# A change to a kernel

A Trainium2 kernel in Tile. Each change is traced through the code before it is run; then its result is given, and at the end why.

## The inputs

From the reference program:

~~~python
D_MODEL = 1024
BATCH = 1
SEQ = 512
DEPTH = 1
HEAD_DIM = 64
FOX_HEADS = 8
FOX_WIDTH = FOX_HEADS * HEAD_DIM
DIFF_HEADS = 4
DIFF_QK_WIDTH = DIFF_HEADS * 2 * HEAD_DIM
DIFF_V_DIM = 2 * HEAD_DIM
DIFF_V_WIDTH = DIFF_HEADS * DIFF_V_DIM
IN_WIDTH = 3 * FOX_WIDTH + FOX_HEADS + 2 * DIFF_QK_WIDTH + DIFF_V_WIDTH + 2 * D_MODEL
MEM_LEN = 256
CROSS_HEADS = 4
CROSS_WIDTH = CROSS_HEADS * HEAD_DIM
N_GROUPS = 4
EXPERTS_PER_GROUP = 8
N_EXPERTS = N_GROUPS * EXPERTS_PER_GROUP
TOP_K = 2
D_FF_EXPERT = 512
MOE_BLOCK = 256
Q_BLOCK = 128
ROPE_THETA = 10000.0
NORM_EPS = 1e-6
SUBLN_EPS = 1e-5
FGATE_BIAS_INIT = 3.0
kernel_name = 'hybrid_fox_diffattn_hmoe_block'
~~~

The reference program's inputs, by name, type and shape:

~~~text
x: float32 [1, 512, 1024]
mem: float32 [1, 256, 1024]
positions: int32 [1, 512]
g_mix: float32 [1, 1024]
w_in: float32 [1, 1024, 5128]
b_fgate: float32 [1, 8]
w_branch_a: float32 [1, 512, 1024]
w_branch_b: float32 [1, 512, 1024]
w_out: float32 [1, 1024, 1024]
lambda_q1: float32 [1, 64]
lambda_k1: float32 [1, 64]
lambda_q2: float32 [1, 64]
lambda_k2: float32 [1, 64]
g_diff_sub: float32 [1, 128]
g_cross: float32 [1, 1024]
g_mem: float32 [1, 1024]
w_cq: float32 [1, 1024, 256]
w_ckv: float32 [1, 1024, 512]
w_co: float32 [1, 256, 1024]
g_ffn: float32 [1, 1024]
w_group: float32 [1, 1024, 4]
b_group: float32 [1, 4]
w_expert: float32 [1, 1024, 32]
b_expert: float32 [1, 32]
w_exp_gate: float32 [1, 32, 1024, 512]
w_exp_up: float32 [1, 32, 1024, 512]
w_exp_down: float32 [1, 32, 512, 1024]
g_final: float32 [1024]
~~~

## The kernel

This version passes the check below. Parts that the changes do not touch are left out, as marked.

~~~python
import math
from contextlib import ExitStack
from fractions import Fraction
import concourse.bass as bass
import concourse.tile as tile
from concourse import mybir
from concourse.bass import ds
from concourse._compat import with_exitstack
F32 = mybir.dt.float32
F32R = mybir.dt.float32r
BF = mybir.dt.bfloat16
I32 = mybir.dt.int32
AF = mybir.ActivationFunctionType
OP = mybir.AluOpType
AX = mybir.AxisListType
P = 128
D = 1024
S = 512
NT = S // P
# ... lines 20 to 22 left out
CAP = 64
# ... lines 24 to 40 left out
):
    nc = tc.nc
    V, A, PE, G = nc.vector, nc.scalar, nc.tensor, nc.gpsimd
    cp = ctx.enter_context(tc.tile_pool(name="cp", bufs=1))
    pgp = ctx.enter_context(tc.tile_pool(name="pgp", bufs=NPG))
    ps = ctx.enter_context(tc.tile_pool(name="ps", bufs=1, space=bass.MemoryType.PSUM))
# ... lines 47 to 51 left out
    def page(shape, dt, name):
        return pgp.tile(list(shape), dt, name=name, tag="pg")
    bufs = {"w": 7, "pt": 5, "xn": 3, "tiny": 32, "ld": NLD}
# ... lines 55 to 62 left out
    def bank(name, tag):
        return ps.tile([P, 512], F32, name=name, tag=tag, bufs={"a": 2, "s": 4, "y": 2}[tag])
# ... lines 65 to 67 left out
    X = [page([P, 2, D], F32, f"x{i}") for i in range(2)]
# ... lines 69 to 86 left out
    XT = [page([P, 2, KD, P], F32, f"xT{i}") for i in range(2)]
# ... lines 88 to 92 left out
    class Stream:
# ... lines 94 to 101 left out
        def load(self, upto):
            while self.loaded < min(upto, 2 * len(self.spec), self.done + self.ahead.get(self.loaded // 2, NLD)):
# ... lines 104 to 106 left out
                if i in self.land:
                    if j == 0:
                        self.land[i] = page([P, k, n], F32, f"wr{i}")
# ... lines 110 to 117 left out
        def split(self, upto):
            while self.done < min(upto, 2 * len(self.spec)):
                i, j = divmod(self.done, 2)
                self.load(self.done + 1)
                _, k, n = self.spec[i]
                if j == 0:
                    self.hl[i] = [self.new.get((i, u), page)([P, k, n], F32R, f"w{u}{i}") for u in "hl"]
# ... lines 125 to 142 left out
        V.tensor_tensor(lo, src, hi.bitcast(F32), op=OP.subtract)
# ... lines 144 to 174 left out
    V.tensor_scalar(identf, jp, 0.0, None, op0=OP.is_equal)
# ... lines 176 to 179 left out
    onesb = c2.tile([P, P], BF, name="onesb")
# ... lines 181 to 200 left out
        V.scalar_tensor_tensor(t, yf, v, yf, op0=OP.mult, op1=OP.mult)
        V.tensor_scalar(t, t, -0.5, 1.5, op0=OP.mult, op1=OP.add)
        y2 = tiny([P, 1], f"{name}_z") if y2 is None else y2
        V.tensor_tensor(y2, yf, t, op=OP.mult)
        return y2
    def rms_stat(src, name, pool=False, out=None):
        junk = work([P, D], BF, name + "_j")
        ss = tiny([P, 1], name + "_ss")
        A.activation(junk, src, AF.Square, accum_out=ss)
        ln = tiny([P, 1], name + "_ln")
        A.activation(ln, ss, AF.Ln, scale=1.0 / D, bias=epsd)
        r0 = tiny([P, 1], name + "_r0")
        A.activation(r0, ln, AF.Exp, scale=-0.5)
        v = tiny([P, 1], name + "_v")
        if not pool:
            V.tensor_scalar(v, ss, 1.0 / D, 1e-6, op0=OP.mult, op1=OP.add)
            return newton(r0, v, name, out)
        G.tensor_scalar(v, ss, 1.0 / D, 1e-6, op0=OP.mult, op1=OP.add)
        t, y = tiny([P, 1], name + "_t"), tiny([P, 1], name + "_z")
        G.tensor_tensor(t, r0, v, op=OP.mult)
        G.tensor_tensor(t, t, r0, op=OP.mult)
        G.tensor_scalar(t, t, -0.5, 1.5, op0=OP.mult, op1=OP.add)
        G.tensor_tensor(y, r0, t, op=OP.mult)
        return y
    def t4(dst, src, n=4):
        for j in range(n):
            PE.transpose(dst[:, j * P:(j + 1) * P], src[:, j * P:(j + 1) * P], identf)
    def mm3(o, lh, ll, rh, rl, first, last):
        PE.matmul(o, lh, rh, start=first, stop=False)
        PE.matmul(o, lh, rl, start=False, stop=False)
        PE.matmul(o, ll, rh, start=False, stop=last)
# ... lines 232 to 234 left out
    HH = [page([P, 4, S], F32R, f"hh{q}") for q in range(2)]
    HL = [page([P, 4, S], F32R, f"hl{q}") for q in range(2)]
    def hk(H, k, sl=slice(0, S)):
        return H[k // 4][:, k % 4, sl]
    fv = page([P, NT, 512], F32, "fv")
# ... lines 240 to 264 left out
    def h_stat():
        ss, ln, r0, v, w = (tiny([P, NT], f"nx_{n}") for n in "slrvw")
        for t in range(NT):
            junk = work([P, D], BF, f"nx{t}_j")
            if t < NT - 1:
                A.activation(junk, xt(t), AF.Square, accum_out=ss[:, t:t + 1])
            else:
                V.tensor_tensor_reduce(junk, xt(t), xt(t), 1.0, 0.0, OP.mult, OP.add, ss[:, t:t + 1])
        A.activation(ln, ss, AF.Ln, scale=1.0 / D, bias=epsd)
        A.activation(r0, ln, AF.Exp, scale=-0.5)
        V.tensor_scalar(v, ss, 1.0 / D, 1e-6, op0=OP.mult, op1=OP.add)
        V.tensor_tensor(w, r0, v, op=OP.mult)
        V.tensor_tensor(w, w, r0, op=OP.mult)
        V.tensor_scalar(w, w, -0.5, 1.5, op0=OP.mult, op1=OP.add)
        V.tensor_tensor(rT, r0, w, op=OP.mult)
    warm = bank("warm", "a")
    for i in range(14):
        PE.matmul(warm[:, 0:P], identf, identf, start=True, stop=True)
# ... lines 283 to 308 left out
    for k in range(KD):
        PE.matmul(pz[0:16, :], lg[:, k, :], hk(HH, k), start=(k == 0), stop=False)
        PE.matmul(pz[0:16, :], lg[:, k, :], hk(HL, k), start=False, stop=(k == KD - 1))
    pR = bank("pR", "y")
    for t in range(NT):
        PE.matmul(pR[:, t * P:(t + 1) * P], rT[:, t:t + 1].to_broadcast([P, P]), identf, start=True, stop=True)
# ... lines 315 to 320 left out
    def fox_unit(c, w, j):
        if c not in fqk:
            fqk[c] = [page([P, 2, 2, S], F32R, f"fqk{c}{u}") for u in "hl"]
# ... lines 324 to 333 left out
    for t in range(NT):
        PE.transpose(pzt[:, t * 16:t * 16 + 16], zT[:, t * P:(t + 1) * P], identf[0:16, 0:16])
# ... lines 336 to 348 left out
    V.scalar_tensor_tensor(logf, zf, 0.0, lna, op0=OP.min, op1=OP.subtract)
    trif = c1.tile([P, P], F32, name="trif")
    V.tensor_scalar(trif, jp, 0.0, None, op0=OP.is_ge)
    identb = c1.tile([P, P], BF, name="identb")
    V.tensor_scalar(identb, jp, 0.0, None, op0=OP.is_equal)
    maskb = c1.tile([P, P], BF, name="maskb")
    V.tensor_scalar(maskb, jp, 0.0, NEG, op0=OP.is_gt, op1=OP.mult)
    ltb = c2.tile([P, P], BF, name="ltb")
    V.tensor_scalar(ltb, jp, 0.0, None, op0=OP.is_ge)
# ... lines 358 to 364 left out
    V.tensor_tensor(sel8, jm, jm2, op=OP.add)
# ... lines 366 to 368 left out
    for u in range(NT):
        PE.matmul(pc[:, 8 * u:32], onesf if u else trif, logf[:, 0:NT - u].rearrange("p t c -> p (t c)"),
# ... lines 371 to 376 left out
    for t in range(NT):
        PE.transpose(pct[0:8, t * P:(t + 1) * P], cq[:, t, :], identf)
# ... lines 379 to 389 left out
    def rotary_angles():
        G.tensor_scalar(gcc, gcc, 0.125, None, op0=OP.mult)
        G.tensor_tensor(wr, wr, gfc[:, :, None].to_broadcast([P, KD, 36]), op=OP.mult)
        rot["sc"] = page([P, 16, P], F32, "rt")
# ... lines 394 to 459 left out
        V.scalar_tensor_tensor(lam, es[0], LAM0, es[1], op0=OP.add, op1=OP.subtract)
    YAH = page([P, 4, S], F32R, "yah")
    YAL = page([P, 4, S], F32R, "yal")
    def qk_mm(banks, rows, d, j, q0, n):
        for u, w in ((0, 0), (0, 1), (1, 0)):
            for o, r0 in zip(banks, rows):
                r = slice(r0, r0 + 64)
                PE.matmul(o[:, 0:n], d[u][r, 0, j, q0:q0 + P], d[w][r, 1, j, 0:n], start=(u + w == 0), stop=False)
    class Fox:
# ... lines 469 to 471 left out
        def prep(self):
            st = Fox.state[self.pr] = {"cb": big(f"cb{self.pr}", (P, 2, S))}
            for i in range(2):
                o = bank(f"cbp{self.pr}{i}", "s")
                h = 2 * self.pr + i
                PE.matmul(o, sel8[:, h:h + 1].to_broadcast([64, P]), cT, start=True, stop=True)
                A.activation(st["cb"][:, i, :], o, AF.Copy)
        def scores(self):
# ... lines 480 to 483 left out
            for i in range(2):
                PE.matmul(self.banks[i][:, b * P:n], identb, maskb, start=False, stop=True)
        def soft(self):
            pr, b, n = self.pr, self.b, self.n
            st = Fox.state[pr]
            self.p = [work([P, S], F32, f"S{pr}{b}{i}") for i in range(2)]
            mx = tiny([P, 2], f"mx{pr}{b}")
            for i in range(2):
                V.tensor_tensor_reduce(self.p[i][:, 0:n], self.banks[i][:, 0:n], st["cb"][:, i, 0:n], 1.0, -3.0e38,
# ... lines 493 to 502 left out
        def combine(self):
            ri = tiny([P, 2], f"ri{self.pr}{self.b}")
            V.reciprocal(ri, self.ls)
            for i in range(2):
                p = self.p[i][:, 0:self.n]
                V.tensor_scalar(p, p, ri[:, i:i + 1], None, op0=OP.mult)
# ... lines 509 to 518 left out
        def av(self):
            pr, b = self.pr, self.b
            st = Fox.state[pr]
            if b == 0:
                st["y"] = bank(f"yo{pr}", "y")
            for j in range(b + 1):
                for i in range(2):
                    h = 2 * pr + i
                    PE.matmul(st["y"][64 * i:64 * i + 64, b * P:(b + 1) * P], fv[:, j, h * 64:h * 64 + 64],
                              self.pt[i][:, j * P:(j + 1) * P], start=(b + j == 0), stop=(j == b),
                              skip_group_check=True)
            if b == NT - 1:
                return lambda: lambda: split(YAH[:, pr, :], YAL[:, pr, :], st["y"])
# ... lines 532 to 539 left out
    def rope_unit(g, w, j):
        if g not in dqk:
            dqk[g] = [page([P, 2, 2, S], F32R, f"dqk{g}{u}") for u in "hl"]
        h, l = (t[:, w, j] for t in dqk[g])
        nm = f"r{g}{w}{j}"
        def evac(j, o):
# ... lines 546 to 548 left out
            def rest():
                sw = bank(nm + "s", "a")
                PE.matmul(sw, swp, h, start=True, stop=False)
                PE.matmul(sw, swp, l, start=False, stop=True)
# ... lines 553 to 559 left out
    class Diff:
# ... lines 561 to 563 left out
        def scores(self):
# ... lines 565 to 569 left out
            for i in range(4):
                PE.matmul(self.banks[i][:, b * P:n], identb, maskb, start=False, stop=True)
# ... lines 572 to 585 left out
        def combine(self):
            g, b, n = self.g, self.b, self.n
            ri = tiny([P, 4], f"dr{g}{b}")
            V.reciprocal(ri, self.ls)
            rl = tiny([P, 4], f"dm{g}{b}")
            V.tensor_scalar(rl, ri, lam, None, op0=OP.mult)
            for u in range(2):
                p1, p2 = self.p[2 * u], self.p[2 * u + 1]
                V.tensor_scalar(p2[:, 0:n], p2[:, 0:n], rl[:, 2 * u + 1:2 * u + 2], None, op0=OP.mult)
                V.scalar_tensor_tensor(p1[:, 0:n], p1[:, 0:n], ri[:, 2 * u:2 * u + 1], p2[:, 0:n],
                                       op0=OP.mult, op1=OP.subtract)
# ... lines 597 to 606 left out
        def av(self):
# ... lines 608 to 611 left out
            for u in range(2):
                h = 2 * g + u
                for j in range(b + 1):
                    PE.matmul(yo[:, b % 2, u], self.pt[u][:, j * P:(j + 1) * P], dv[:, j, h * P:(h + 1) * P],
# ... lines 616 to 630 left out
        def finish(self):
            g, b = self.g, self.b
            pt = bank(f"tz{g}{b}", "a")
            for u in range(2):
                for hh in range(2):
                    PE.transpose(pt[:, (2 * hh + u) * P:(2 * hh + u + 1) * P], self.yn[:, 2 * u + hh, :], identf)
# ... lines 637 to 645 left out
    def mem_load():
        M["x"] = page([P, 2, D], F32, "mt")
        nc.sync.dma_start(M["x"], mem[0].rearrange("(t p) d -> p t d", p=P))
        M["g"] = gvec(g_mem, "gb_mem")
    def mem_stat():
        ss = tiny([P, 2], "nm_ss")
        for t in range(2):
            junk = work([P, D], BF, f"nm{t}_j")
            A.activation(junk, M["x"][:, t], AF.Square, accum_out=ss[:, t:t + 1])
# ... lines 655 to 658 left out
    def mem_trans(t):
        if t == 0:
            M["h"] = page([P, KD, MEM], F32R, "mth")
            M["l"] = page([P, KD, MEM], F32R, "mtl")
# ... lines 663 to 670 left out
    def kv_unit(i, j):
        if "k" not in M:
            M["k"] = page([P, 4, MEM], F32R, "kch")
# ... lines 674 to 700 left out
    def gate_unit(br_, c, j):
        key = (br_, c // 2)
        if key not in GT:
            GT[key] = page([P, 4, S], F32, f"g{br_}{c // 2}")
# ... lines 705 to 710 left out
    def branch_unit(br_, c, j):
# ... lines 712 to 716 left out
        def evac(between=None):
# ... lines 718 to 721 left out
            if not MH:
                for i in range(2):
                    MH[i] = page([P, KD, S // 2], F32R, f"mh{i}")
                    ML[i] = page([P, KD, S // 2], F32R, f"ml{i}")
# ... lines 726 to 781 left out
    its = [Fox(pr, b) for pr in range(4) for b in range(NT)] + [Diff(g, b) for g in range(2) for b in range(NT)]
# ... lines 783 to 787 left out
    prev = fin = done = rows = None
    W.lazy = True
    Fox(0, 0).prep()
    for n, it in enumerate(its):
# ... lines 792 to 799 left out
        fin2 = prev.av() if prev is not None else None
# ... lines 801 to 808 left out
        if n == 7:
            dv = page([P, NT, 512], F32, "dv")
        it.combine()
# ... lines 812 to 832 left out
        if n == 15:
            YB["h"] = page([P, 4, S], F32R, "ybh")
            YB["l"] = page([P, 4, S], F32R, "ybl")
        done, prev, fin = prev, it, fin2
# ... lines 837 to 840 left out
    fin2 = prev.av()
# ... lines 842 to 845 left out
    prev.scale()
# ... lines 847 to 849 left out
    while units:
# ... lines 851 to 856 left out
        if n == 4:
            X = [page([P, 2, D], F32, f"xr{i}") for i in range(2)]
# ... lines 859 to 865 left out
    bufs = {"w": 1, "tiny": 32, "q": 2, "qt": 1, "y": 2, "hT": 2, "R": NT}
# ... lines 867 to 869 left out
    def out_unit(t, c, *more):
# ... lines 871 to 876 left out
        for u in (t, *more):
            if more:
                out_part(o[u], u, wh, wl, KD - 1)
            xs = xt(u)[:, 256 * c:256 * c + 256]
            V.tensor_tensor(xs, o[u], xs, op=OP.add)
# ... lines 882 to 906 left out
    def cross_scores(t):
        CX["s", t] = banks = [bank(f"cs{t}{i}", "s") for i in range(2)]
        q, k = CX["qt", t], M["k"]
        for m in range(2):
            for u, w in ((0, 0), (0, 1), (1, 0)):
                for i in range(2):
                    r = slice(64 * i, 64 * i + 64)
                    PE.matmul(banks[i][:, m * MEM:(m + 1) * MEM], q[r, u, m], k[r, 2 * w + m], start=(m + u + w == 0),
# ... lines 915 to 942 left out
    def cross_av(t):
        yo = bank(f"cy{t}", "y")
        for m in range(2):
            for j in range(2):
                for i in range(2):
                    h = 2 * m + i
                    PE.matmul(yo[64 * i:64 * i + 64, m * P:m * P + P], M["v"][:, j, h * 64:h * 64 + 64],
# ... lines 950 to 953 left out
    def cross_out(t):
        wh, wl = W.hl[c_co]
        y = CX["yT", t]
        for c in range(2):
# ... lines 958 to 960 left out
            xs = xt(t)[:, sl]
            V.tensor_tensor(xs, o, xs, op=OP.add)
    L = cp.tile([P, NT, 36], F32, name="L")
    def ffn_split(t):
        if t % 2 == 0:
            for u in "hl":
                CX[u, t // 2] = page([P, 2, D], F32R, f"hn{u}{t // 2}")
# ... lines 968 to 970 left out
        V.scalar_tensor_tensor(l, xt(t), r, h.bitcast(F32), op0=OP.mult, op1=OP.subtract)
# ... lines 972 to 979 left out
    def router(t):
        hT = CX["hT", t]
        o = bank(f"lg{t}", "yyaa"[t])
        for k in range(KD):
            PE.matmul(o[0:36, 0:P], wr[:, k], hT[:, k], start=(k == 0), stop=(k == KD - 1))
# ... lines 985 to 987 left out
    def router_t(t):
        o = bank(f"lgt{t}", "yyaa"[t])
        PE.transpose(o[:, 0:36], CX["lT", t], identf[0:36, 0:36])
        V.scalar_tensor_tensor(L[:, t], o[:, 0:36], CX["nf", t], br, op0=OP.mult, op1=OP.add)
    def iota(shape, pattern, base, mult, name, pool=cp):
# ... lines 993 to 1003 left out
    identr = cp.tile([NE, NE], BF, name="identr")
    G.tensor_copy(identr, identf[0:NE, 0:NE])
    Mb = cp.tile([P, NT, NE], BF, name="Mb")
# ... lines 1007 to 1022 left out
        def compare(out, v, k, op, by=None):
# ... lines 1024 to 1047 left out
    def ranks(t):
        if t == 0:
            CX["pr"] = bank("pr", "y")
        for u in range(t + 1):
            PE.matmul(CX["pr"][:, t * NE:(t + 1) * NE], ltb if u == t else onesb, Mb[:, u], start=(t == 0),
# ... lines 1053 to 1059 left out
    def gather(q, kb, t, o, first):
        for u in "hl":
            PE.matmul(o, CX[u, t // 2][:, t % 2, kb * P:(kb + 1) * P], GQ[q][:, t].rearrange("p e s -> p (e s)"),
# ... lines 1063 to 1117 left out
    for step in """T0 N0 U20 Q0 U21 K0 T1 N1 U30 U22 W Q1 S0 M0 K1 U23 U31 N2 T2 S1 P0 Q2 M1 U32 A0 U33 K2 T3 O0 N3 S2
        M2 Q3 P1 X0 K3 F0 A1 S3 M3 P2 R0 O1 L0 P3 F1 z0.0 A2 X1 z0.1 z0.2 z0.3 z0.4
        z0.5 A3 z0.6 z0.7 z0.8 O2 z0.9 z0.10 z0.11 E E E E R1 z0.12 z0.13 H0 X2 F2 L1 r0 O3 o0 z1.0 z1.1 H1 z1.2 z1.3
# ... lines 1121 to 1126 left out
        elif f == "E":
            EX.load(page)
# ... lines 1129 to 1141 left out
    for n in range(len(EX.pool), RING):
        EX.load(page2 if 10 <= n < 10 + NPG2 else page)
    pr = CX["pr"]
    for u in range(NT):
        PE.matmul(pr[:, NT * NE:NT * NE + NE], onesb, Mb[:, u], start=False, stop=(u == NT - 1),
# ... lines 1147 to 1162 left out
        V.tensor_reduce(gw, ge, axis=AX.X, op=OP.add)
# ... lines 1164 to 1166 left out
        V.scalar_tensor_tensor(gw, ex, 1.0, gw, op0=OP.add, op1=OP.mult)
        V.reciprocal(gw, gw)
        V.tensor_tensor(ex, gw, ex, op=OP.mult)
# ... lines 1170 to 1172 left out
        V.tensor_tensor(ws[0], ws[0], ws[1], op=OP.add)
        split(whl[:, :, :, 0], whl[:, :, :, 1], ws[0])
    WS = {}
    mA = mt([P, 5, 256], "A", F32, 1)
    def gather_out(q, kb, o):
        if kb == 0:
            XG[q] = page([P, KD, QUAD * CAP], F32, "xg")
# ... lines 1180 to 1196 left out
        V.tensor_tensor(off, a, n, op=OP.subtract)
# ... lines 1198 to 1202 left out
        V.tensor_tensor(b, off, a, op=OP.subtract)
# ... lines 1204 to 1212 left out
        V.tensor_tensor(rk, rk, zz, op=OP.add)
        V.tensor_tensor(n, n, b, op=OP.add)
# ... lines 1215 to 1227 left out
    def run_gather(r, kb):
# ... lines 1229 to 1232 left out
        for t in range(NT):
            for u in "hl":
                PE.matmul(o, CX[u, t // 2][:, t % 2, kb * P:(kb + 1) * P], CX["G", r][:, t, 0:n],
                          start=(t == 0 and u == "h"), stop=(t == NT - 1 and u == "l"))
        A.activation(CG[0][:, kb, 0:n], o, AF.Copy, scale=gfc[:, kb:kb + 1])
    def windows(p):
        q, qi = divmod(p, 2)
        XG[q] = XG[0]
        for a in range(2):
# ... lines 1242 to 1244 left out
            s0 = (2 * qi + a) * CAP
            A.activation(XG[0][:, :, s0:s0 + CAP], CG[0][:, :, ds(w, CAP)], AF.Copy)
    def slot_weights(q):
        o = bank("ws", "s")
        for i in range(2):
            for t in range(NT):
                PE.matmul(o[:, 4 * i:4 * i + 4], GQ[q][:, t, 2 * i:2 * i + 2].rearrange("p e s -> p (e s)"),
# ... lines 1252 to 1258 left out
    def gate_up(gu, xg, w, i):
        for j in range(2):
            for f in range(2):
                PE.matmul(gu[64 * f:64 * f + 64, :], xg(2 * i + j), w[:, :, j, 256 * f:256 * f + 256],
# ... lines 1263 to 1275 left out
    def down(hT, w, f, y, js=(0, 1)):
        for j in js:
            for a in range(len(hT)):
                PE.matmul(y[j][64 * a:64 * a + 64, :], hT[a][:, f % 2, f // 2], w(a, f)[:, j, f % 2],
                          start=(f == 0), stop=(f == 3))
    def down_out(y, ws, rows, y2=None, js=(0, 1)):
        y2 = y2 or mt([P, 2, 2, FF], "Y", F32R, 1)
        yh, yl = y2[:, 0], y2[:, 1]
        for j in js:
            A.activation(yh[rows, j], y[j][rows], AF.Copy, scale=ws)
            V.scalar_tensor_tensor(yl[rows, j], y[j][rows], ws, yh[rows, j].bitcast(F32), op0=OP.mult, op1=OP.subtract)
        return yh[rows], yl[rows]
    at = xt
    def combine(y, oh, t):
        banks = [bank(f"cb{j}", "s") for j in range(2)]
        for u in range(2):
            for j in range(2):
                PE.matmul(banks[j], oh[:, t * P:(t + 1) * P], y[u][:, j], start=(u == 0), stop=(u == 1))
        for j in range(2):
            sl = slice(512 * j, 512 * j + 512)
            xs = at(t)[:, sl]
            V.tensor_tensor(xs, banks[j], xs, op=OP.add)
    rkT = mA[0:NE, 3].bitcast(BF)
    def slots_t(p):
        o = bank("oh", "s")
        for a in range(2):
            PE.matmul(o[64 * a:64 * a + 64, :], identr[:, 2 * p + a:2 * p + a + 1].to_broadcast([NE, CAP]), rkT,
                      start=True, stop=True)
        oh = mt([P, S], "ohT", F32R, 1)
        V.tensor_scalar(oh, o, slot_p, None, op0=OP.is_equal)
        return oh
    def ranks_t():
        prt = bank("prt", "y")
        for t in range(NT):
            PE.transpose(prt[0:NE, t * P:(t + 1) * P], rk[:, t], identf)
        A.activation(rkT, prt[0:NE, :], AF.Copy)
    def overflow():
        spare = NPG2 - sum(EX.pool[n] is page2 for n in range(6 * NE - 4, 6 * NE))
        mreg = nc.values_load(cnti[0:1, NE:NE + 1], min_val=0, max_val=2 * S)
        with tc.If(mreg > CAP):
            with tc.For_i(0, NE, 1) as e:
                ce = nc.values_load(cnti[0:1, ds(e, 1)], min_val=0, max_val=2 * S)
                with tc.If(ce > CAP):
                    pages = [EX.fetch(page2 if i < spare else page, e, i) for i in range(6)]
                    sa = page([P, 1024], F32, "sa")
                    so = page([P, 1024], F32R, "oho")
                    oh = so[0:CAP, 256:768]
                    yo = page([P, 2, 2, FF], F32R, "yo")
                    sb = sa[:, 0:16]
                    rke, wse = sb[:, 0:NT], sb[0:CAP, 4:5]
                    V.tensor_copy(rke, rk[:, :, ds(e, 1)].rearrange("p t o -> p (t o)"))
                    wte = so[:, 768:776].rearrange("p (t u) -> p t u", u=2)
                    V.tensor_copy(wte, whl[:, :, ds(e, 1)].rearrange("p t o u -> p t (o u)"))
                    with tc.For_i(1, 2 * S // CAP, 1) as c:
                        with tc.If(ce > c * CAP):
                            V.tensor_scalar(rke, rke, -float(CAP), None, op0=OP.add)
                            g = so[:, 0:256].rearrange("p (t s) -> p t s", t=NT)
                            V.tensor_tensor(g, rke[:, :, None].to_broadcast([P, NT, CAP]),
                                            slot_f[:, None, :].to_broadcast([P, NT, CAP]), op=OP.is_equal)
                            xg = sa[:, 256:768].rearrange("p (k s) -> p k s", k=KD)
                            for kb in range(KD):
                                o = bank("gao", "s")[:, 0:CAP]
                                for t in range(NT):
                                    for u in "hl":
                                        PE.matmul(o, CX[u, t // 2][:, t % 2, kb * P:(kb + 1) * P], g[:, t],
                                                  start=(t == 0 and u == "h"), stop=(t == NT - 1 and u == "l"))
                                V.tensor_scalar(xg[:, kb], o, gfc[:, kb:kb + 1], None, op0=OP.mult)
                            ow = bank("wso", "s")
                            for t in range(NT):
                                PE.matmul(ow[0:CAP, 0:2], g[:, t], wte[:, t], start=(t == 0), stop=(t == NT - 1))
                            V.tensor_reduce(wse, ow[0:CAP, 0:2], axis=AX.X, op=OP.add)
                            po = bank("poh", "s")
                            for t in range(NT):
                                PE.transpose(po[0:CAP, t * P:(t + 1) * P], g[:, t].bitcast(F32), identf)
                            V.tensor_copy(oh, po[0:CAP, :])
                            gu = bank("guo", "a")
                            for i in range(4):
                                gate_up(gu, lambda k: xg[:, k], pages[i], i)
                            hT = [hidden_t(silu_mul(gu, sa[:, 768:1024], sa[:, 768:1024]), slot4(sa[:, 256:512]))]
                            y = [bank(f"ydo{j}", "a") for j in range(2)]
                            for f in range(4):
                                down(hT, lambda a, f: pages[4 + f // 2], f, y)
                            y = down_out(y, wse, slice(0, CAP), yo)
                            for t in range(NT):
                                combine(y, oh, t)
    xb = {}
    def x_bank(t):
        xb[t] = b = bank(f"xb{t}", "assy"[t])
        PE.matmul(b, identf, at(t)[:, 512:], start=True, stop=False)
    def first_rows(i):
        if i == 0:
            gather0(NT - 1, 0)
        if i < 3:
            gather0(NT - 1, i + 1)
        for i in [0, 1] if i == 0 else [i + 1] if i < 3 else []:
            for j in range(2):
                gather_out(0, 2 * i + j, CX["g0"][i][:, 256 * j:256 * j + 256])
    places()
    prev, ahead = None, 0
    for p in range(NE // 2):
        q, qi = divmod(p, 2)
        more = q + 1 < NE // QUAD
        final = not more and qi == 1
        h = []
        for a in range(2):
            e = 2 * p + a
            sl = slice((2 * qi + a) * CAP, (2 * qi + a + 1) * CAP)
            gu = bank(f"gu{e}", "a")
            for i in range(4):
                if e == 0:
# ... lines 1386 to 1393 stand in the diff
            if a == 0 and p in (1, 5, 9):
                for t in range(NT):
                    run_onehot((1, 5, 9).index(p), t)
                    if p == 1:
                        onehot(1, t)
            if a == 0 and more and qi == 0 and p > 0:
                for t in range(NT):
                    onehot(q + 1, t)
            if a == 0 and p == NE // 2 - 2:
                gfin = gq.tile([P, D], F32, name="gfin", tag="G")
                nc.sync.dma_start(gfin, bcast(g_final, D))
        hT = [hidden_t(h[0], slot4(mA[:, 1]))]
        if p == 0:
            slot_weights(0)
            ranks_t()
# ... lines 1409 to 1416 stand in the diff
                hT.append(hidden_t(h[1], slot4(mA[:, 2])))
        if late:
            slot_weights(q + 1)
        if 1 <= p < NE // 2 - 1 and run is None:
            windows(p + 1)
        oh = slots_t(p)
        y = [bank(f"yd{j}", "y") for j in range(2)]
        if final:
            break
        for f in range(4):
            down(hT, lambda a, f: EX.pages[2 * p + a, 4 + f // 2], f, y)
            if f % 2 == 1:
                EX.used(12 * p + 8 + f // 2 * 2, 12 * p + 9 + f // 2 * 2)
        prev = (down_out(y, WS[p], slice(0, P)), oh)
        ahead = 0
        if run is not None:
            for kb in range(KD):
                run_gather(run, kb)
            windows(p + 1)
            for ahead in range(2):
                combine(*prev, ahead)
            ahead = 2
    ov = out[0].rearrange("(t p) d -> p t d", p=P)
    junk = page([P, 512], BF, "junk")
    st = mt([P, 8, NT], "st", bufs=1)
    y2 = mt([P, 2, 2, FF], "Y", F32R, 1)
    def down_half(j, fs=range(4)):
        for f in fs:
            down(hT, lambda a, f: EX.pages[2 * p + a, 4 + f // 2], f, y, (j,))
    def rows(o, t, j, first):
        for u in range(2):
            PE.matmul(o, oh[:, t * P:(t + 1) * P], y2[:, u, j], start=first and u == 0, stop=(u == 1))
    def half_sum(t):
        b = bank(f"cl{t}", "sass"[t])
        rows(b, t, 0, True)
        xs = at(t)[:, 0:512]
        V.tensor_tensor(xs, b, xs, op=OP.add)
    def half_stat(t):
        xs = at(t)[:, 0:512]
        A.activation(junk, xs, AF.Square, accum_out=st[:, 0, t:t + 1])
    def half_gain(t):
        xs = at(t)[:, 0:512]
        V.tensor_tensor(xs, xs, gfin[:, 0:512], op=OP.mult)
    def last(t):
        rows(xb[t], t, 1, False)
        A.activation(junk, xb[t], AF.Square, accum_out=st[:, 1, t:t + 1])
    def mean(t):
        s0, s1, q, v = (st[:, i, t:t + 2] for i in range(4))
        V.tensor_scalar(q, s0, 1.0 / D, 1e-6, op0=OP.mult, op1=OP.add)
        V.scalar_tensor_tensor(v, s1, 1.0 / D, q, op0=OP.mult, op1=OP.add)
    def root(t):
        v, ln, r0 = (st[:, i, t:t + 2] for i in range(3, 6))
        A.activation(ln, v, AF.Ln)
# ... lines 1470 to 1479 stand in the diff
        A.activation(xo[:, 0:512], at(t)[:, 0:512], AF.Copy, scale=r)
        V.scalar_tensor_tensor(xo[:, 512:], xb[t], r, gfin[:, 512:], op0=OP.mult, op1=OP.mult)
        for sl in (slice(0, 512), slice(512, D)):
            nc.sync.dma_start(ov[:, t, sl], xo[:, sl])
    down_half(0)
    down_out(y, WS[p], slice(0, P), y2, (0,))
    down_half(1, (0, 1))
    overflow()
    A.preload_act_table_set("natural_log_exp_and_others")
    for t in range(2):
        half_sum(t)
        half_stat(t)
    x_bank(0)
    down_half(1, (2, 3))
    half_gain(0)
    half_gain(1)
    down_out(y, WS[p], slice(0, P), y2, (1,))
    for t in range(2, NT):
        half_sum(t)
        half_stat(t)
    x_bank(1)
    last(0)
    half_gain(2)
    last(1)
    x_bank(2)
    mean(0)
    last(2)
    root(0)
    x_bank(3)
    last(3)
    half_gain(3)
    factor(0)
    norm(0)
    mean(2)
    root(2)
    norm(1)
    factor(2)
    norm(2)
    norm(3)
_INV_FREQ = (
    1.0, 0.7498942017555237, 0.5623413324356079, 0.4216965138912201,
    0.3162277638912201, 0.23713737726211548, 0.17782793939113617, 0.1333521455526352,
    0.10000000149011612, 0.0749894231557846, 0.05623413249850273, 0.04216964915394783,
    0.03162277489900589, 0.023713737726211548, 0.017782794311642647, 0.013335213996469975,
    0.009999999776482582, 0.007498942315578461, 0.005623413249850273, 0.0042169648222625256,
    0.003162277629598975, 0.0023713738191872835, 0.0017782794311642647, 0.0013335214462131262,
    0.0010000000474974513, 0.0007498941849917173, 0.000562341301701963, 0.0004216965171508491,
    0.0003162277571391314, 0.00023713737027719617, 0.00017782794020604342, 0.0001333521504420787,
)
_INS = ['x', 'mem', 'w_branch_a', 'w_branch_b', 'w_out', 'g_mem', 'w_cq', 'w_ckv', 'w_co', 'x_t', 'w_inp', 'small_g', 'small_a', 'small_b', 'small_c', 'g_final',
        'w_gu', 'w_dn']
_OUTS = [((1, 512, 1024), 'float32')]
def kernel(**inputs):
    import numpy as _np
    import concourse.bacc as _bacc
    import concourse.tile as _tile
    from concourse import mybir as _mybir
    from concourse.bass_utils import run_bass_kernel_spmd as _run
    nc = _bacc.Bacc("TRN2", target_bir_lowering=False, num_devices=1, dynamic_dma_scratch_size=1024)
    arrays, args = {}, []
    given = {n: _np.asarray(a) for n, a in inputs.items()}
    given["x_t"] = given["x"][0].reshape(NT, P, KD, P).transpose(0, 3, 2, 1).reshape(NT, P, KD * P)
    w = given["w_in"][0]
    w2 = _np.concatenate([w[:, :1536], w[:, 1544:]], axis=1)
    given["w_inp"] = w2.reshape(KD, P, 20, 256).transpose(2, 1, 0, 3).reshape(20, P, KD * 256)
    def cols(v):
        return v.reshape(-1, P).T
    def rows(v):
        return _np.broadcast_to(v.reshape(1, -1), (P, v.size))
    def tiles(v):
        return v.reshape(KD, P, -1).transpose(1, 0, 2).reshape(P, -1)
    pos = cols(given["positions"].reshape(-1).astype(_np.int32)).copy().view(_np.float32)
    small = [_np.zeros((P, 8), _np.float32), cols(given["g_cross"]), rows(given["b_fgate"]),
             rows(_np.array(_INV_FREQ, dtype=_np.float32))]
    small += [rows(given[n]) for n in ("lambda_q1", "lambda_k1", "lambda_q2", "lambda_k2")]
    small += [tiles(w[:, 1536:1544]), cols(given["g_diff_sub"]), pos, _np.zeros((P, 28), _np.float32)]
    given["small_g"] = cols(given["g_mix"])
    given["small_a"] = _np.concatenate(small, axis=1)
    given["small_b"] = _np.concatenate([tiles(_np.concatenate([given["w_group"][0], given["w_expert"][0]], axis=1)),
                                        rows(given["b_group"]), rows(given["b_expert"])], axis=1)
    given["small_c"] = cols(given["g_ffn"])
    gate, up, down = (_np.asarray(inputs[n])[0] for n in ("w_exp_gate", "w_exp_up", "w_exp_down"))
    gu = _np.stack([w.reshape(NE, 4, 2, P, FF) for w in (gate, up)], axis=2)
    given["w_gu"] = gu.transpose(0, 1, 4, 2, 3, 5).reshape(NE, 4, P, 4 * FF)
    given["w_dn"] = down.reshape(NE, 2, 2, P, 2, FF).transpose(0, 1, 3, 4, 2, 5).reshape(NE, 2, P, 4 * FF)
    for name in _INS:
        a = _np.ascontiguousarray(given[name])
        arrays[f"in_{name}_dram"] = a
        args.append(nc.dram_tensor(f"in_{name}_dram", a.shape, _mybir.dt.from_np(a.dtype), kind="ExternalInput").ap())
    for i, (shape, dtype) in enumerate(_OUTS):
        dt = _mybir.dt.from_np(_np.dtype(dtype))
        args.append(nc.dram_tensor(f"out_{i}_dram", shape, dt, kind="ExternalOutput").ap())
    with _tile.TileContext(nc) as tc:
        tile_hybrid_block(tc, *args)
    r = _run(nc, [arrays], core_ids=[0])
    got = tuple(r.results[0][f"out_{i}_dram"] for i in range(len(_OUTS)))
    return got[0]
~~~

## The check

Each version is built for the chip and then run in the instruction-level simulator with its race detector on. The run must end, and the outputs must be finite and agree with the reference within bounds. A version can fail by a data race, a semaphore race, a deadlock, NaN or inf, wrong values, a read of memory that it has not written, or a refusal by the build. The simulator fills memory that was never written with NaN and refuses most reads of bytes that still belong to an earlier tile. Tile gives a tile its slot at its first write; tiles of one tag take their slots in the order in which the code first writes them, while other ready work may be reordered; a deadlock over slots is found when the kernel is built.

## Change 1, to the kernel above

~~~diff
--- before.py
+++ after.py
@@ -1386,8 +1386,8 @@
                     first_rows(i)
                 gate_up(gu, lambda k: XG[q][:, k, sl], EX.pages[e, i], i)
                 EX.used(12 * p + 4 * a + i)
-                if final and a == 0 and i >= 2:
-                    combine(*prev, i - 2)
+                if final and (a, i) in ((0, 2), (0, 3), (1, 0)):
+                    combine(*prev, 2 if a else i - 2)
             if e == 0:
                 weights()
             h.append(silu_mul(gu, mA[:, 4 * a], mA[:, 4 * a]))
@@ -1409,8 +1409,8 @@
         late = more and qi == 1
         run = {i // 2 - 1: r for r, (i, _) in enumerate(RUNS)}.get(p)
         for t in range(NT):
-            if final and t < 2:
-                combine(*prev, 2 + t)
+            if final and t == 0:
+                combine(*prev, 3)
             elif prev is not None and not final and ahead + t < NT:
                 combine(*prev, ahead + t)
             if t == 1:
@@ -1470,10 +1470,9 @@
         A.activation(r0, ln, AF.Exp, scale=-0.5)
     def factor(t):
         v, _, r0, w, r = (st[:, i, t:t + 2] for i in range(3, 8))
-        V.tensor_tensor(w, r0, v, op=OP.mult)
-        V.tensor_tensor(w, w, r0, op=OP.mult)
-        V.tensor_scalar(w, w, -0.5, 1.5, op0=OP.mult, op1=OP.add)
-        V.tensor_tensor(r, r0, w, op=OP.mult)
+        V.scalar_tensor_tensor(w, r0, -0.5, r0, op0=OP.mult, op1=OP.mult)
+        V.tensor_tensor(w, w, v, op=OP.mult)
+        V.scalar_tensor_tensor(r, w, 1.5, r0, op0=OP.add, op1=OP.mult)
     def norm(t):
         r = st[:, 7, t:t + 1]
         xo = page([P, D], F32, "xo")
~~~

### Trace

1. Hunks in order.
 - Hunk 1, in the `for i in range(4)` loop under `for a in range(2)`: the final pass now calls `combine(*prev, ...)` at (a, i) = (0, 2), (0, 3) and (1, 0). `combine` touches two PSUM banks of tag "s" (`bufs` 4), the tiles in `prev` (Y and ohT) and `at(t)`.
 - Hunk 2, in the `for t in range(NT)` loop after `hT = [hidden_t(h[0], ...)]`: the final pass calls `combine(*prev, 3)` at t = 0 only.
 - Hunk 3, in `factor`: four VectorE instructions on columns of `st` become three. No new tile, tag or shape.

2. Coverage of row tiles: is every t from 0 to 3 added exactly once in the final pass?
 - Index expression `2 if a else i - 2`: (0, 2) gives 0, (0, 3) gives 1, (1, 0) gives 2. Pairs such as (0, 0), (1, 2) and (1, 3) are not in the tuple.
 - The later loop at t = 0 gives 3. At t = 1, 2, 3 the first condition is false and control reaches `elif prev is not None and not final and ahead + t < NT`, which `not final` makes false.
 - The set is {0, 1, 2, 3}, each once. The old code gave 0 and 1 in the `i` loop, then 2 and 3 from `2 + t`. The sets are equal.
 - For a middle pass, say p = 5, `final` is false, so hunk 1 does nothing and the `elif` applies as before. For p = 0, `prev` is None and neither branch fires.

3. Is `prev` still intact at all four calls? It holds `(down_out(y, WS[p], slice(0, P)), oh)` from the pass before.
 - `down_out` takes a Y tile with one buffer. The next Y tile in the printed code is `y2 = mt([P, 2, 2, FF], "Y", F32R, 1)` after the loop's `break`, first written by `down_out(y, WS[p], slice(0, P), y2, (0,))`.
 - `oh` comes from `slots_t`, tag "ohT", one buffer. The next `slots_t(p)` stands after the t loop, hence after `combine(*prev, 3)` in code.
 - All four reads are therefore written before the next writer of either slot. The move makes the t = 2 reads earlier, and none later. Tile adds the wait of the next writer on these readers. This suspicion is closed by the position of `oh = slots_t(p)`.

4. Is there a slot cycle on tag "s"? Each `combine` first writes two of the four banks.
 - Calls 0 and 1 fill four banks. Call 2, at (1, 0), needs the banks of call 0, which are free after its two `V.tensor_tensor(xs, banks[j], xs, op=OP.add)`.
 - Those adds need only the four matmuls of call 0 and `xs`. They stand earlier on VectorE than anything of a = 1.
 - Between call 1 and call 2 the code has `silu_mul(gu, mA[:, 4 * a], ...)` for a = 0, whose body is left out. Its printed arguments are the completed a = 0 `gu` and `mA`. It needs no result of call 2.
 - The PE order around call 2 is `gate_up` of a = 1, i = 0, then the combine matmuls, then `gate_up` i = 1. The `gu` of e + 1 takes the second bank of tag "a", so it does not hang on "s".
 - Call 3 follows `hidden_t(h[0], ...)`, whose body is left out, and takes banks that earlier calls free. The adds of calls 1 and 2 depend on nothing later. Whatever bank `hidden_t` takes, its work has inputs that are all written before call 3, so no cycle is visible.

5. Does a combine in the middle of the `gu` accumulation upset the written bits? At (1, 0) the group in the `gu` bank is open. The Trainium skill's PSUM page says that a first matmul's clear covers its own 2 KiB bank in the quadrants written, and only that bank. `banks[j]` are separate "s" tiles of `[P, 512]` F32, a whole bank each, so `start=(u == 0)` there leaves the bits of `gu` alone. The old code already opened a combine inside `gu` at (0, 2), but the closing fact is the bank separation. Reads of `banks[j]` by VectorE while PE writes `gu` are on different banks, so no collision arises.

6. Do the moved adds meet another access to `at(t)`? Row tile 2 is read and written by VectorE at (1, 0). The later readers, such as the overflow `combine`, `half_sum(2)` and `x_bank(2)`, are all after in code, and Tile orders read after write. The same holds for row tile 3, whose add moved from t = 1 to t = 0.

7. What of the work beside call 3 in the t loop? At t = 1 the printed lines reach `hT.append(hidden_t(h[1], slot4(mA[:, 2])))`. It now comes after call 3 instead of between other calls' neighbours. It writes `mA[:, 2]`, while `combine` touches no `mA`. `oh` compares against `rkT`, which is `mA[0:NE, 3]`, and is untouched here.

8. `factor` by algebra. Slices are `st[:, i, t:t + 2]` for i from 3 to 7: v = 3, ln = 4, r0 = 5, w = 6, r = 7.
 - Old: w = r0·v, then w·r0, then -0.5·w + 1.5, then r = r0·w. So r = r0(1.5 − 0.5·v·r0²).
 - New: `scalar_tensor_tensor(w, r0, -0.5, r0, mult, mult)` gives −0.5·r0². `tensor_tensor(w, w, v)` gives −0.5·v·r0². `scalar_tensor_tensor(r, w, 1.5, r0, add, mult)` gives (w + 1.5)·r0.
 - The argument order is (out, in0, scalar, in1), as in the mean step `v = s1 / D + q`. The values agree up to rounding, since the factor of −0.5 is exact.

9. Who writes the operands before `factor`? v is written by `mean(t)`, r0 by `root(t)`. The calls run `mean(0)`, `root(0)`, `factor(0)`, and `mean(2)`, `root(2)`, `factor(2)`. w is written by the first new instruction before the second reads it. r at index 7 is written before `norm` reads `st[:, 7, t:t + 1]`: `factor(0)` fills columns 0 and 1 for `norm(0)` and `norm(1)`, `factor(2)` fills 2 and 3.

10. Legality of the new operands. All are SBUF, F32, `[P, 2]`, starting at partition 0. The Trainium skill's VectorE page names a hang for two SBUF inputs starting in different quadrants; here both start in quadrant 0. In-place `w` covers identical elements with two inputs, so no 2-port mode shifts halves. Same-engine reads after writes of w need a semaphore, which Tile places.

11. Weighing. Coverage, slot order, bits and algebra all close on printed lines; the unseen bodies of `silu_mul` and `hidden_t` are the residual doubt. The riskiest new access is the combine at (1, 0), inside the open `gu` group and reusing "s" banks; it is closed by the earlier VectorE adds of call 0 and by the separate banks. The forecast is that this version passes.

Verdict before the run: it passes the check (chance of passing: 95 in 100).

### Result

The version passed the check.

## Why change 1 passed

A near version deadlocked:

~~~text
DeadlockException: Deadlock detected!
Tile gao_7941 (needed by I-7871, BassTileConditionalBlock from kernel.py::1315) is waiting for a slot of tag 's' of pool 'ps' (bufs=4); only 2 of that tag's slots are held (by xb0_7767, xb1_7778), but this control-flow block can't start until as many are free as its body uses.
If the tiles on a line above must be live at the same time, raise bufs= for their tag or give some of them another tag.
  line 1580, in kernel: with _tile.TileContext(nc) as tc:
~~~

From that version to this one (the hunks that bear on the fault; 2 others are left out):

~~~diff
--- before.py
+++ after.py
@@ -1360,13 +1360,4 @@
                                 combine(y, oh, t)
     xb = {}
-    def keep(y, oh, t):
-        xb[t] = bank(f"xb{t}", "s")
-        o = bank(f"cb{t}", "s")
-        for u in range(2):
-            PE.matmul(xb[t], oh[:, t * P:(t + 1) * P], y[u][:, 1], start=(u == 0), stop=False)
-        for u in range(2):
-            PE.matmul(o, oh[:, t * P:(t + 1) * P], y[u][:, 0], start=(u == 0), stop=(u == 1))
-        xs = at(t)[:, 0:512]
-        V.tensor_tensor(xs, o, xs, op=OP.add)
     def x_bank(t):
         xb[t] = b = bank(f"xb{t}", "assy"[t])
@@ -1396,8 +1387,6 @@
                 gate_up(gu, lambda k: XG[q][:, k, sl], EX.pages[e, i], i)
                 EX.used(12 * p + 4 * a + i)
-                if final and a == 0 and i >= 2:
-                    keep(*prev, i - 2)
-                if final and a == 1 and i == 0:
-                    combine(*prev, 2)
+                if final and (a, i) in ((0, 2), (0, 3), (1, 0)):
+                    combine(*prev, 2 if a else i - 2)
             if e == 0:
                 weights()
@@ -1502,27 +1489,31 @@
         half_sum(t)
         half_stat(t)
+    x_bank(0)
     down_half(1, (2, 3))
     half_gain(0)
     half_gain(1)
     down_out(y, WS[p], slice(0, P), y2, (1,))
-    half_sum(2)
-    half_sum(3)
-    half_stat(2)
+    for t in range(2, NT):
+        half_sum(t)
+        half_stat(t)
+    x_bank(1)
+    last(0)
+    half_gain(2)
+    last(1)
     x_bank(2)
-    for t in (2, 0, 1):
-        last(t)
+    mean(0)
+    last(2)
+    root(0)
     x_bank(3)
     last(3)
-    last_stat(2)
-    for t in range(2):
-        last_sum(t)
-        last_stat(t)
-    V.tensor_tensor_reduce(junk2, at(3)[:, 0:512], at(3)[:, 0:512], 1.0, 0.0, OP.mult, OP.add, st[:, 0, 3:4])
-    half_gain(2)
     half_gain(3)
-    last_stat(3)
-    factor()
-    for t in range(NT):
-        norm(t)
+    factor(0)
+    norm(0)
+    mean(2)
+    root(2)
+    norm(1)
+    factor(2)
+    norm(2)
+    norm(3)
 _INV_FREQ = (
     1.0, 0.7498942017555237, 0.5623413324356079, 0.4216965138912201,
~~~

The place most easily broken is the four "s" banks of pool `ps` when `overflow()` starts. The message states the rule: a control-flow block cannot start until as many slots of a tag are free as its body uses.

The near version wrote `xb[t] = bank(f"xb{t}", "s")` inside `keep`, called at `if final and a == 0 and i >= 2:`, so for t = 0 and 1. Its matmuls had `stop=False`, and `last(t)` needed the banks later, after `overflow()`. So `xb0` and `xb1` still held two of the four "s" slots when the block asked for `gao`; the other two were not enough, and the build refused.

Here all four final calls are `combine`. Its banks `cb0` and `cb1` are last read by `V.tensor_tensor(xs, banks[j], xs, op=OP.add)`, which waits for nothing after the block. Moving call 2 earlier carries no bank across `overflow()`. Every `xb` bank is first written by `x_bank`, called only after `overflow()`, with tags "assy".

The sums also hold: t = 0, 1, 2, 3 are each added once, before `slots_t(p)` rewrites "ohT" and before the last `down_out` rewrites "Y". The new `factor` still gives r0·(1.5 − 0.5·v·r0²). Nothing here was run on a chip.

The trace in hindsight. The forecast was right. Steps 2, 3, 4 and 8 decide it: coverage, lifetime of `prev`, bank turnover, algebra.

Step 7 is false: "It now comes after call 3 instead of between other calls' neighbours". Before the change, `combine(*prev, 2 + t)` at t = 1 was call 3 and already stood ahead of `if t == 1:`, so `hT.append` followed call 3 then too. Its "`oh` compares against `rkT`" is also wrong: `slots_t` compares its bank `o` against `slot_p`, and `rkT` is an operand of the matmuls that fill `o`.

Step 4 did not ask whether an "s" bank stays held at `overflow()`, the risk the near version met; `combine` closes it. Its account of `silu_mul` and `hidden_t` rested on left-out bodies, and step 10's SBUF claim on the left-out `mt`. The pass settles the doubt over a slot cycle in the build.

To carry over. When a change moves PSUM work to before a conditional block, check which banks of each tag are still held when that block starts against the number its body uses, as well as the order of the moved calls.
